# Start of the first FFN up-projection: finer-grained loading and splitting of the first weight unit and first activation blocks, plus a TensorE warm-up

A Trainium2 kernel in raw Bass, reviewed for correctness before it was run.

## The reference

~~~python
import jax, jax.numpy as jnp
from jax import lax
import numpy as np
D_MODEL = 2048
BATCH = 1
SEQ = 256
DEPTH = 1
N_HEADS = 16
HEAD_DIM = 128
ATTN_WIDTH = N_HEADS * HEAD_DIM
MOBA_BLOCK = 256
MOBA_TOPK = 3
Q_CHUNK = 64
CONV_WIDTH = 1024
CONV_KERNEL = 31
D_FF = 5632
LN_EPS = 1e-5
DN_ALPHA = (2 * DEPTH) ** 0.25
DN_BETA = (8 * DEPTH) ** -0.25
IN_SPLITS = [ATTN_WIDTH, ATTN_WIDTH, ATTN_WIDTH, 2 * CONV_WIDTH, D_MODEL, D_MODEL]
IN_COLS = sum(IN_SPLITS)
kernel_name = "moba_conformer_gated_hybrid_deepnorm"
def alibi_slopes():
    return jnp.asarray(np.array([2.0 ** (-8.0 * (h + 1) / N_HEADS) for h in range(N_HEADS)], dtype=np.float32))
def layer_norm(x, g, b):
    xf = x.astype(jnp.float32)
    mu = jnp.mean(xf, -1, keepdims=True)
    var = jnp.mean(jnp.square(xf - mu), -1, keepdims=True)
    return ((xf - mu) * lax.rsqrt(var + LN_EPS)).astype(x.dtype) * g + b
def swiglu(x, wg, wu, wd):
    return (jax.nn.silu(x @ wg) * (x @ wu)) @ wd
def moba_attention(q, k, v):
    B, H, S, Dh = q.shape
    L = MOBA_BLOCK
    nb = -(-S // L)
    pad = ((0, 0), (0, 0), (0, nb * L - S), (0, 0))
    kp = jnp.pad(k, pad)
    vp = jnp.pad(v, pad)
    k_blk = kp.reshape(B, H, nb, L, Dh)
    v_blk = vp.reshape(B, H, nb, L, Dh)
    k_mean = jnp.mean(k_blk.astype(jnp.float32), axis=3)
    q_blk = jnp.arange(S) // L
    gate = jnp.einsum('bhsd,bhnd->bhsn', q.astype(jnp.float32), k_mean)
    past = jnp.arange(nb)[None, :] < q_blk[:, None]
    gate = jnp.where(past, gate, -jnp.inf)
    n_sel = min(MOBA_TOPK, nb)
    _, sel_idx = lax.top_k(gate, n_sel)
    sel_valid = jnp.arange(n_sel)[None, :] < q_blk[:, None]
    scale = HEAD_DIM ** -0.5
    slopes = alibi_slopes()
    sl4 = slopes.reshape(1, H, 1, 1)
    sl5 = slopes.reshape(1, H, 1, 1, 1)
    bi = jnp.arange(B)[:, None, None, None]
    hi = jnp.arange(H)[None, :, None, None]
    def chunk(c):
        t0 = c * Q_CHUNK
        t = t0 + jnp.arange(Q_CHUNK)
        q_c = lax.dynamic_slice_in_dim(q, t0, Q_CHUNK, axis=2)
        idx_c = lax.dynamic_slice_in_dim(sel_idx, t0, Q_CHUNK, axis=2)
        val_c = lax.dynamic_slice_in_dim(sel_valid, t0, Q_CHUNK, axis=0)
        k_sel = k_blk[bi, hi, idx_c]
        v_sel = v_blk[bi, hi, idx_c]
        s_sel = idx_c[..., None] * L + jnp.arange(L)
        sc_sel = jnp.einsum('bhqd,bhqnld->bhqnl', q_c, k_sel).astype(jnp.float32) * scale
        sc_sel = sc_sel - sl5 * (t[:, None, None] - s_sel).astype(jnp.float32)
        sc_sel = jnp.where(val_c[:, :, None], sc_sel, -jnp.inf)
        own0 = (t0 // L) * L
        k_own = lax.dynamic_slice_in_dim(kp, own0, L, axis=2)
        v_own = lax.dynamic_slice_in_dim(vp, own0, L, axis=2)
        s_own = own0 + jnp.arange(L)
        sc_own = jnp.einsum('bhqd,bhld->bhql', q_c, k_own).astype(jnp.float32) * scale
        sc_own = sc_own - sl4 * (t[:, None] - s_own[None, :]).astype(jnp.float32)
        sc_own = jnp.where(s_own[None, :] <= t[:, None], sc_own, -jnp.inf)
        scores = jnp.concatenate([sc_sel.reshape(B, H, Q_CHUNK, n_sel * L), sc_own], axis=-1)
        p = jax.nn.softmax(scores, axis=-1)
        p_sel = p[..., :n_sel * L].reshape(B, H, Q_CHUNK, n_sel, L).astype(v.dtype)
        p_own = p[..., n_sel * L:].astype(v.dtype)
        return (jnp.einsum('bhqnl,bhqnld->bhqd', p_sel, v_sel)
                + jnp.einsum('bhql,bhld->bhqd', p_own, v_own))
    outs = lax.map(chunk, jnp.arange(S // Q_CHUNK))
    return outs.transpose(1, 2, 0, 3, 4).reshape(B, H, S, Dh)
def conformer_conv(u, w_dw, b_dw, ln_g, ln_b, w_pw2):
    a, g = jnp.split(u, 2, axis=-1)
    h = a * jax.nn.sigmoid(g)
    h = lax.conv_general_dilated(h, w_dw, window_strides=(1,), padding=[(CONV_KERNEL - 1, 0)],
                                 dimension_numbers=('NWC', 'WIO', 'NWC'),
                                 feature_group_count=CONV_WIDTH) + b_dw
    h = jax.nn.silu(layer_norm(h, ln_g, ln_b))
    return h @ w_pw2
def token_mixer(h, w_in, conv_dw, conv_db, conv_ln_g, conv_ln_b, w_conv_out, w_attn_out, w_out):
    B, S, _ = h.shape
    z = h @ w_in
    q, k, v, u, ga, gc = jnp.split(z, list(np.cumsum(IN_SPLITS)[:-1]), axis=-1)
    to_heads = lambda t: t.reshape(B, S, N_HEADS, HEAD_DIM).transpose(0, 2, 1, 3)
    o = moba_attention(to_heads(q), to_heads(k), to_heads(v))
    y_attn = o.transpose(0, 2, 1, 3).reshape(B, S, ATTN_WIDTH) @ w_attn_out
    y_conv = conformer_conv(u, conv_dw, conv_db, conv_ln_g, conv_ln_b, w_conv_out)
    merged = jax.nn.sigmoid(ga) * y_attn + jax.nn.sigmoid(gc) * y_conv
    return merged @ w_out
def setup_inputs(seed: int = 0) -> dict:
    key = jax.random.key(seed)
    ks = jax.random.split(key, 24)
    f32 = jnp.float32
    nrm = lambda k, shape, s: jax.random.normal(k, shape, f32) * s
    gain = lambda k, n: 1.0 + nrm(k, (DEPTH, n), 0.02)
    bias = lambda k, n: nrm(k, (DEPTH, n), 0.02)
    return {
        "x": jax.random.normal(ks[0], (BATCH, SEQ, D_MODEL), f32),
        "ln1_g": gain(ks[1], D_MODEL), "ln1_b": bias(ks[2], D_MODEL),
        "ffn1_wg": nrm(ks[3], (DEPTH, D_MODEL, D_FF), D_MODEL ** -0.5),
        "ffn1_wu": nrm(ks[4], (DEPTH, D_MODEL, D_FF), D_MODEL ** -0.5),
        "ffn1_wd": nrm(ks[5], (DEPTH, D_FF, D_MODEL), DN_BETA * D_FF ** -0.5),
        "w_in": nrm(ks[6], (DEPTH, D_MODEL, IN_COLS), D_MODEL ** -0.5),
        "conv_dw": nrm(ks[7], (DEPTH, CONV_KERNEL, 1, CONV_WIDTH), CONV_KERNEL ** -0.5),
        "conv_db": bias(ks[8], CONV_WIDTH),
        "conv_ln_g": gain(ks[9], CONV_WIDTH), "conv_ln_b": bias(ks[10], CONV_WIDTH),
        "w_conv_out": nrm(ks[11], (DEPTH, CONV_WIDTH, D_MODEL), DN_BETA * CONV_WIDTH ** -0.5),
        "w_attn_out": nrm(ks[12], (DEPTH, ATTN_WIDTH, D_MODEL), DN_BETA * ATTN_WIDTH ** -0.5),
        "w_out": nrm(ks[13], (DEPTH, D_MODEL, D_MODEL), DN_BETA * D_MODEL ** -0.5),
        "ln2_g": gain(ks[14], D_MODEL), "ln2_b": bias(ks[15], D_MODEL),
        "ffn2_wg": nrm(ks[16], (DEPTH, D_MODEL, D_FF), D_MODEL ** -0.5),
        "ffn2_wu": nrm(ks[17], (DEPTH, D_MODEL, D_FF), D_MODEL ** -0.5),
        "ffn2_wd": nrm(ks[18], (DEPTH, D_FF, D_MODEL), DN_BETA * D_FF ** -0.5),
        "ln3_g": gain(ks[19], D_MODEL), "ln3_b": bias(ks[20], D_MODEL),
    }
def reference(x, ln1_g, ln1_b, ffn1_wg, ffn1_wu, ffn1_wd, w_in, conv_dw, conv_db, conv_ln_g, conv_ln_b,
              w_conv_out, w_attn_out, w_out, ln2_g, ln2_b, ffn2_wg, ffn2_wu, ffn2_wd, ln3_g, ln3_b):
    h = x
    for l in range(DEPTH):
        h = layer_norm(DN_ALPHA * h + 0.5 * swiglu(h, ffn1_wg[l], ffn1_wu[l], ffn1_wd[l]), ln1_g[l], ln1_b[l])
        mix = token_mixer(h, w_in[l], conv_dw[l], conv_db[l], conv_ln_g[l], conv_ln_b[l],
                          w_conv_out[l], w_attn_out[l], w_out[l])
        h = layer_norm(DN_ALPHA * h + mix, ln2_g[l], ln2_b[l])
        h = layer_norm(DN_ALPHA * h + 0.5 * swiglu(h, ffn2_wg[l], ffn2_wu[l], ffn2_wd[l]), ln3_g[l], ln3_b[l])
    return h
_drawn_inputs = setup_inputs
def setup_inputs(seed=0):
    import zlib
    import numpy as np
    out = dict(_drawn_inputs(seed))
    spreads = {}
    factors = {'ln1_g': 2.681,
     'ln1_b': 2.69,
     'conv_db': 8.0,
     'conv_ln_g': 160.699,
     'conv_ln_b': 168.867,
     'ln2_g': 2.757,
     'ln2_b': 2.718,
     'ln3_g': 24.644,
     'ln3_b': 24.365}
    for name, (base, spread) in spreads.items():
        noise = np.random.default_rng([zlib.crc32(name.encode()), seed]).standard_normal(out[name].shape)
        drawn = base * np.exp(spread * noise) if base else spread * noise
        out[name] = __import__('jax').numpy.asarray(drawn.astype(out[name].dtype))
    for name, factor in factors.items():
        out[name] = (out[name] * factor).astype(out[name].dtype)
    return out
~~~

## The kernel before

This version passed the check below.

Parts that the change does not touch are left out, as marked.

~~~python
from contextlib import ExitStack
import numpy as np
import concourse.bass as bass
from concourse import mybir
F32 = mybir.dt.float32
F32R = mybir.dt.float32r
ACT = mybir.ActivationFunctionType
ALU = mybir.AluOpType
AX_X = mybir.AxisListType.X
P = 128
D = 2048
T = 256
TT = T // P
FF = 5632
H = 16
DH = 128
CC = 1024
TAPS = 31
PAD = TAPS - 1
EPS = 1e-5
ALPHA = 2.0 ** 0.25
SCALE = DH ** -0.5
COLS = 512
UK = 2
UNIT = UK * COLS
RAW = 4
SPLIT = 8
GROUP = 4
KD = D // P
UD = KD // UK
KF = FF // P
UF = KF // UK
KC = CC // P
UC = KC // UK
NFF = FF // COLS
ND = D // COLS
BLK = COLS // P
HG = 4
NG = H // HG
NORM_ORDER = ((0, 0), (0, 1), (1, 0), (1, 1), (0, 2), (0, 3), (1, 2), (1, 3))
START = ((slice(0, 2), (0,)), (slice(2, 4), (1,)), (slice(4, 8), (2, 3)), (slice(8, 12), (4, 5)),
         (slice(12, 16), (6, 7)))
SC = 3 * P
class Segment:
    def __init__(self, before, n, chunks, iters):
        self.n, self.chunks, self.iters = n, chunks, iters
        if before is None:
            self.unit0, self.chunk0, self.raw0, self.split0, self.loads0 = 0, 0, 0, 0, [0] * RAW
        else:
            b = before
            self.unit0 = b.unit0 + b.n * b.iters
            self.chunk0 = b.chunk0 + b.chunks * b.iters
            self.raw0, self.split0 = (b.raw0 + b.n) % RAW, (b.split0 + b.n) % SPLIT
            self.loads0 = [x + y * b.iters for x, y in zip(b.loads0, b.loads_per_iteration())]
    def loads_per_iteration(self):
        return [sum(self.raw(j) == s for j in range(self.n)) for s in range(RAW)]
    def raw(self, j):
        return (self.raw0 + j) % RAW
    def split(self, j):
        return (self.split0 + j) % SPLIT
    def unit(self, i, j):
        return self.n * i + (self.unit0 + j)
    def loaded(self, i, j):
        s = self.raw(j)
        earlier = sum(self.raw(k) == s for k in range(j))
        return 16 * self.loads_per_iteration()[s] * i + 16 * (self.loads0[s] + earlier + 1)
    def before(self, i, j, slots):
        back = slots
        if self.n % slots and not (isinstance(i, int) and i == 0):
            back = self.n % slots if j < self.n % slots else self.n % slots + slots
            if j >= slots:
                back = slots
        v = self.unit(i, j) + 1 - back
        return None if isinstance(v, int) and v <= 0 else v
    def chunk(self, i, c):
        return self.chunks * i + (self.chunk0 + c)
def segments():
    up1 = Segment(None, 2 * UD, 2, NFF)
    down1 = Segment(up1, UF, 1, ND)
    conv_in = Segment(down1, 4 * UD, 4, 1)
    first_q = Segment(conv_in, UD, 1, 1)
# ... lines 82 to 89 left out
def build(nc, stream, xT, x, ln, conv_ln, conv_w, conv_b, consts, out):
    up1, down1, conv_in, first_q, heads, gates, attn_out, conv_out, mix_out, up2, down2 = segments()
    ctx = ExitStack()
    with ctx:
# ... lines 94 to 123 left out
        assert top[0] <= nc.sbuf_usable_end, (top[0], nc.sbuf_usable_end)
        x_stage = place("x_stage", [P, KD, T], at=hid_at)
        ln_gb = {0: place("ln1_gb", [P, 2, D], at=hid_at)}
        ln_gb[2] = ln_gb[0]
        at = [hid_at]
        def mix(name, shape, dt=F32):
            t = place(name, shape, dt, at=at[0])
            at[0] += 4 * int(np.prod(shape[1:]))
            return t
        sig = mix("sig", [P, 2 * ND, TT, COLS])
# ... lines 134 to 144 left out
        pT = place("pT", [P, HG, SC], at=gc_at + 4 * HG * SC)
        cacc = place("cacc", [P, 2, T], at=gc_at + 8 * HG * SC)
        ln_gb[1] = place("ln2_gb", [P, 2, D], at=gc_at)
        cT_hi = place("cT_hi", [P, KC, T], F32R, at=x_at)
        cT_lo = place("cT_lo", [P, KC, T], F32R, at=x_at + 4 * KC * T)
        ct = place("ct", [P, TT, CC], at=x_at + 8 * KC * T)
        cgb = place("cgb", [P, 2, CC], at=x_at + 8 * KC * T + 4 * TT * CC)
        acc = ctx.enter_context(nc.psum_tensor("acc", [P, 4, COLS], F32))
        tb = ctx.enter_context(nc.psum_tensor("tb", [P, 4, COLS], F32))
        def sem(name):
            return ctx.enter_context(nc.semaphore(name))
        raw_loaded = [sem(f"raw_loaded{s}") for s in range(RAW)]
        hi_ready = sem("hi_ready")
        lo_ready = sem("lo_ready")
        unit_used = sem("unit_used")
        tile0_full = sem("tile0_full")
        acc_out = [sem("acc_out0"), sem("acc_out1")]
        tr_full = sem("tr_full")
        lhs_hi = sem("lhs_hi")
        lhs_lo = sem("lhs_lo")
        x_loaded = [sem(f"x_loaded{q}") for q in range(len(START))]
        res_loaded = sem("res_loaded")
        ident_loaded = sem("ident_loaded")
        gb_loaded = sem("gb_loaded")
        cgb_loaded = sem("cgb_loaded")
        alibi_loaded = sem("alibi_loaded")
        cw_loaded = sem("cw_loaded")
        half_ready = sem("half_ready")
        ln_step = sem("ln_step")
        var_ready = sem("var_ready")
        rstd_ready = sem("rstd_ready")
        ln_ready = sem("ln_ready")
        ch_ready = sem("ch_ready")
        conv_step = sem("conv_step")
        qk_ready = sem("qk_ready")
        s_ready = sem("s_ready")
        smax_ready = sem("smax_ready")
        exp_ready = sem("exp_ready")
        p_ready = sem("p_ready")
        pT_ready = sem("pT_ready")
        silu_ready = sem("silu_ready")
        gated = sem("gated")
        merged = sem("merged")
        stored = sem("stored")
        u0_down1 = NFF
        u0_conv = u0_down1 + ND
        u0_q = u0_conv + 2
        u0_heads = u0_q + 1
        u1_heads = NFF + 2
        u0_gates = u0_heads + 2 * NG
        u1_attn = u1_heads + 2 * NG
        u0_convo = u0_gates + ND - 1
        u0_mix = u0_convo + ND
        u0_up2 = u0_mix + ND
        u1_up2 = u1_attn + ND
        u0_down2 = u0_up2 + NFF
        b_up1 = len(START)
        b_ln1 = b_up1 + 2 * NFF
        b_heads = b_ln1 + 8
        b_convt = b_heads + 2 * NG
        b_merge = b_convt + 4
        b_ln2 = b_merge + 2 * ND
        b_up2 = b_ln2 + 8
        t_up1 = 0
        t_ln1 = 2 * NFF
        t_conv = t_ln1 + 8
        t_heads = t_conv + 4
        TH = 2 + 2 + HG + HG + 2
        t_convo = t_heads + TH * NG
        t_convt = t_convo + 4
        t_merge = t_convt + 4
        t_ln2 = t_merge + 2 * ND
        t_up2 = t_ln2 + 8
        def f32(ap):
            return ap.bitcast(F32)
        block = ctx.enter_context(nc.Block())
        @block.sync
        def _(sp):
            def load(seg, i, j):
                v = seg.before(i, j, RAW)
                if v is not None:
                    sp.wait_ge(lo_ready, v)
                src = stream[bass.ds(seg.unit(i, j), 1)].rearrange("a p n -> p (a n)")
                sp.dma_start(raw[:, seg.raw(j)], src).then_inc(raw_loaded[seg.raw(j)], 16)
            def loads(seg, first=0):
                with sp.Fori(first, seg.iters) as i:
                    for j in range(seg.n):
                        load(seg, i, j)
            def load_once(seg):
                for j in range(seg.n):
                    load(seg, 0, j)
            def load_gb(n, dst):
                for k in range(2):
                    sp.dma_start(dst[:, k], ln[2 * n + k:2 * n + k + 1].to_broadcast([P, D])).then_inc(gb_loaded, 16)
            for q, (blocks, units) in enumerate(START):
                sp.dma_start(x_stage[:, blocks], xT[:, blocks]).then_inc(x_loaded[q], 16)
                for j in units:
                    load(up1, 0, j)
            sp.dma_start(ident[:], consts[:, 0:P]).then_inc(ident_loaded, 16)
            load(up1, 0, UD)
            sp.dma_start(res[:], x).then_inc(res_loaded, 16)
            for j in range(UD + 1, up1.n):
                load(up1, 0, j)
            loads(up1, 1)
            load_once(down1)
            loads(down1, 1)
            sp.wait_ge(unit_used, down1.unit(ND - 1, UD))
            load_gb(0, ln_gb[0])
            load_once(conv_in)
            load_once(first_q)
            sp.dma_start(alibi[:], consts[:, P:P + SC + H]).then_inc(alibi_loaded, 16)
            sp.dma_start(cw[:, 0:KC * TAPS], conv_w).then_inc(cw_loaded, 16)
            sp.dma_start(cw[:, KC * TAPS:], conv_b).then_inc(cw_loaded, 16)
            loads(heads)
            loads(gates)
            for j in range(attn_out.n):
                load(attn_out, 0, j)
            sp.wait_ge(unit_used, attn_out.unit(0, 0))
            for k in range(2):
                sp.dma_start(cgb[:, k], conv_ln[k:k + 1].to_broadcast([P, CC])).then_inc(cgb_loaded, 16)
            loads(attn_out, 1)
            load_once(conv_out)
            load_once(mix_out)
            sp.wait_ge(merged, 2 * ND)
            load_gb(1, ln_gb[1])
            loads(mix_out, 1)
            loads(up2)
            load_once(down2)
            loads(down2, 1)
            sp.wait_ge(unit_used, down2.unit(ND - 1, UD))
            load_gb(2, ln_gb[2])
            for n, (t, p) in enumerate((t, p) for t in range(TT) for p in range(ND)):
                sp.wait_ge(ln_ready, 18 + n + 1)
                cols = slice(p * COLS, (p + 1) * COLS)
                sp.dma_start(out[t * P:(t + 1) * P, cols], res[:, t, cols]).then_inc(stored, 16)
            sp.wait_ge(stored, 16 * TT * ND)
        @block.scalar
        def _(act):
            def hi(seg, i, *units):
                for j in units:
                    v = seg.before(i, j, SPLIT)
                    if v is not None:
                        act.wait_ge(unit_used, v)
                    act.wait_ge(raw_loaded[seg.raw(j)], seg.loaded(i, j))
                    act.activation(w_hi[:, seg.split(j)], raw[:, seg.raw(j)], ACT.Copy).then_inc(hi_ready, 1)
            def tile_full(seg, i, c, last, t):
                if t == 0:
                    act.wait_ge(tile0_full, seg.chunk(i, c) + 1)
                else:
                    act.wait_ge(unit_used, seg.unit(i, last) + 1)
            def block_hi(dst, bank, filled):
                act.wait_ge(tr_full, filled)
                act.activation(dst, tb[:, bank].rearrange("p (b n) -> p b n", b=BLK), ACT.Copy).then_inc(lhs_hi, 1)
            def gate(seg, i, func):
                for t in range(TT):
                    tile_full(seg, i, 0, UD - 1, t)
                    act.activation(act_sb[:, t], acc[:, t], func).then_inc(acc_out[0], 1)
            def after_norm(seg, t0):
                def piece_hi(n):
                    t, p = NORM_ORDER[n]
                    block_hi(xT_hi[:, BLK * p:BLK * (p + 1), t * P:(t + 1) * P], 2 * t + p % 2, t0 + n + 1)
                hi(seg, 0, 0, 1, 2, 3)
                piece_hi(0)
# ... lines 308 to 316 left out
                piece_hi(6)
                piece_hi(7)
            def hidden_hi(i, t0):
                for t in range(TT):
                    block_hi(hT_hi[:, bass.ds(BLK * i, BLK), t * P:(t + 1) * P], t, 2 * i + (t0 + t + 1))
            def up(seg, i, t0, start):
                if start is None:
                    hi(seg, i, 0, 1, 2, 3, 4, 5, 6, 7)
                    hidden_hi(i - 1, t0)
                else:
                    start()
                hi(seg, i, 8, 9, 10, 11)
                gate(seg, i, ACT.Silu)
                hi(seg, i, 12, 13, 14, 15)
            def down(seg, t0):
                hi(seg, 0, *range(8))
                hidden_hi(NFF - 1, t0)
                hi(seg, 0, *range(8, UF))
                with act.Fori(1, ND) as i:
                    hi(seg, i, *range(UF))
            def first():
                for q, (blocks, units) in enumerate(START):
                    act.wait_ge(x_loaded[q], 16)
                    act.activation(xT_hi[:, blocks], x_stage[:, blocks], ACT.Copy).then_inc(lhs_hi, 1)
                    hi(up1, 0, *units)
            up(up1, 0, t_up1, first)
            with act.Fori(1, NFF) as i:
                up(up1, i, t_up1, None)
            down(down1, t_up1)
            def conv_block(n):
                for t in range(TT):
                    act.wait_ge(tr_full, t_conv + 2 * n + t + 1)
                    act.activation(ch[:, BLK * n:BLK * (n + 1), PAD + t * P:PAD + (t + 1) * P],
                                   tb[:, t].rearrange("p (b n) -> p b n", b=BLK), ACT.Copy).then_inc(ch_ready, 1)
            def conv_gate(c, last):
                for t in range(TT):
                    tile_full(conv_in, 0, c, last, t)
                    act.activation(act_sb[:, t], acc[:, t], ACT.Sigmoid).then_inc(acc_out[0], 1)
            after_norm(conv_in, t_ln1)
            hi(conv_in, 0, 8, 9, 10, 11)
            conv_gate(0, UD - 1)
            hi(conv_in, 0, *range(12, 24))
            conv_block(0)
# ... lines 360 to 364 left out
            with act.Fori(0, NG) as g:
                tg = TH * g + t_heads
                hi(heads, g, 0, 1, 2, 3)
                for t in range(TT):
                    if t == 0:
                        act.wait_ge(tile0_full, heads.chunk(g, 0))
                        act.wait_ge(tr_full, tg - TH + 4)
                    else:
                        act.wait_ge(unit_used, heads.unit(g, 0))
                    act.activation(act_sb[:, t], acc[:, t], ACT.Copy).then_inc(acc_out[0], 1)
                hi(heads, g, 4, 5, 6, 7)
                for t in range(TT):
                    act.wait_ge(tr_full, tg + (t + 1))
                    act.activation(qT[:, :, t * P:(t + 1) * P], tb[:, t].rearrange("p (b n) -> p b n", b=HG),
                                   ACT.Copy).then_inc(qk_ready, 1)
                hi(heads, g, 8, 9, 10, 11)
                for t in range(TT):
                    tile_full(heads, g, 0, UD - 1, t)
                    act.activation(act_sb[:, t], acc[:, 2 + t], ACT.Copy).then_inc(acc_out[1], 1)
                hi(heads, g, 12, 13, 14, 15)
                for t in range(TT):
                    act.wait_ge(tr_full, tg + (2 + t + 1))
                    act.activation(kT[:, :, t * P:(t + 1) * P], tb[:, 2 + t].rearrange("p (b n) -> p b n", b=HG),
                                   ACT.Copy).then_inc(qk_ready, 1)
                hi(heads, g, 16, 17, 18, 19)
                for t in range(TT):
                    tile_full(heads, g, 1, 2 * UD - 1, t)
                    act.activation(vt[:, t], acc[:, t], ACT.Copy).then_inc(acc_out[0], 1)
                hi(heads, g, 20, 21, 22, 23)
                act.wait_ge(smax_ready, 3 * g + 3)
# ... lines 395 to 404 left out
                for h in range(HG):
                    act.wait_ge(tr_full, tg + (8 + h + 1))
                    act.activation(pT[:, h], tb[:, h, 0:SC], ACT.Copy).then_inc(pT_ready, 1)
                for b in range(2):
                    act.wait_ge(tr_full, tg + (12 + b + 1))
                    act.activation(oT_hi[:, bass.ds(4 * g + 2 * b, 2)],
                                   tb[:, b].rearrange("p (h n) -> p h n", h=2), ACT.Copy).then_inc(lhs_hi, 1)
            def conv_out_gate(i):
                for t in range(TT):
# ... lines 414 to 456 left out
        def _(dve):
            steps = [0]
            pieces_done = [0]
            def lo(seg, i, *units):
                for j in units:
                    dve.wait_ge(hi_ready, seg.unit(i, j) + 1)
                    s = seg.split(j)
                    dve.tensor_tensor(w_lo[:, s], raw[:, seg.raw(j)], f32(w_hi[:, s]),
                                      ALU.subtract).then_inc(lo_ready, 1)
            def tile_full(seg, i, c, last, t):
                if t == 0:
# ... lines 468 to 470 left out
            def block_lo(dst, hi_part, bank, done):
                dve.wait_ge(lhs_hi, done)
                dve.tensor_tensor(dst, tb[:, bank].rearrange("p (b n) -> p b n", b=BLK), f32(hi_part),
                                  ALU.subtract).then_inc(lhs_lo, 1)
            def step(ins):
                ins.then_inc(ln_step, 1)
                steps[0] += 1
                return steps[0]
            def add_rows(t, cols, seg, i, uses):
                tile_full(seg, i, 0, seg.n - 1, t)
                dve.scalar_tensor_tensor(out=res[:, t, cols], in0=res[:, t, cols], scalar=ALPHA, in1=acc[:, t],
                                         op0=ALU.mult, op1=ALU.add).then_inc(acc_out[0], 1)
            def row_stats(t, c, cols, use):
                dve.wait_ge(acc_out[0], 2 * use + t + 1)
                return dve.bn_stats(stats[:, t, c], res[:, t, cols])
# ... lines 486 to 490 left out
            def norm_pieces(t, pieces, gb):
# ... lines 492 to 500 left out
                for p, mark in zip(pieces, marks):
                    cols = slice(p * COLS, (p + 1) * COLS)
                    dve.wait_ge(ln_step, mark)
                    dve.scalar_tensor_tensor(out=res[:, t, cols], in0=act_sb[:, p % 2], scalar=rstd[:, t],
                                             in1=gb[:, 1, cols], op0=ALU.mult, op1=ALU.add).then_inc(ln_ready, 1)
            last_cols = slice((ND - 1) * COLS, D)
            def norm(seg, u0, n, b0, nxt):
# ... lines 508 to 541 left out
            def hidden(seg, i, last, use):
                for t in range(TT):
                    dve.wait_ge(acc_out[0], 2 * use + (t + 1))
                    tile_full(seg, i, 1, last, t)
                    dve.scalar_tensor_tensor(out=act_sb[:, t], in0=act_sb[:, t], scalar=0.5, in1=acc[:, 2 + t],
                                             op0=ALU.mult, op1=ALU.mult).then_inc(acc_out[1], 1)
            def hidden_lo(i, b0):
                for t in range(TT):
                    rows = slice(t * P, (t + 1) * P)
                    block_lo(hT_lo[:, bass.ds(BLK * i, BLK), rows], hT_hi[:, bass.ds(BLK * i, BLK), rows], t,
                              2 * i + (b0 + t + 1))
            def up(seg, u0, b0, start):
                start()
                lo(seg, 0, *range(8, 16))
# ... lines 556 to 560 left out
                    lo(seg, i, *range(8, 16))
            def down(seg, before, u_up, u0, b0):
                lo(seg, 0, 0, 1, 2, 3)
                hidden(before, NFF - 1, 2 * UD - 1, u_up + NFF - 1)
                lo(seg, 0, 4, 5, 6, 7)
                hidden_lo(NFF - 1, b0)
                lo(seg, 0, *range(8, UF))
                with dve.Fori(1, ND) as i:
                    rows_before(seg, i, u0, lambda: lo(seg, i, 0, 1), lambda: lo(seg, i, 2, 3, 4))
                    lo(seg, i, *range(5, UF))
            def rows_before(seg, i, u0, ahead, between):
                cols = bass.ds(COLS * (i - 1), COLS)
                ahead()
                add_rows(0, cols, seg, i - 1, None)
                between()
                dve.wait_ge(acc_out[0], 2 * i + (2 * u0 - 1))
                dve.bn_stats(stats[:, 0, bass.ds(i - 1, 1)].rearrange("p a b -> p (a b)"), res[:, 0, cols])
                add_rows(1, cols, seg, i - 1, None)
                dve.wait_ge(acc_out[0], 2 * i + 2 * u0)
                dve.bn_stats(stats[:, 1, bass.ds(i - 1, 1)].rearrange("p a b -> p (a b)"), res[:, 1, cols])
            def first():
                for q, (blocks, units) in enumerate(START):
                    dve.wait_ge(lhs_hi, q + 1)
                    dve.tensor_tensor(xT_lo[:, blocks], x_stage[:, blocks], f32(xT_hi[:, blocks]),
                                      ALU.subtract).then_inc(lhs_lo, 1)
                    lo(up1, 0, *units)
            up(up1, 0, b_up1, first)
            dve.wait_ge(res_loaded, 16)
            down(down1, up1, 0, u0_down1, b_up1)
            norm(down1, u0_down1, 0, b_ln1, conv_in)
            def conv_value(c, last, use):
                for t in range(TT):
                    dve.wait_ge(acc_out[0], 2 * use + t + 1)
                    tile_full(conv_in, 0, c, last, t)
                    dve.tensor_tensor(act_sb[:, t], act_sb[:, t], acc[:, 2 + t], ALU.mult).then_inc(acc_out[1], 1)
            dve.memset(ch[:, :, 0:PAD], 0.0).then_inc(conv_step, 2)
            lo(conv_in, 0, *range(8, 20))
            conv_value(1, 2 * UD - 1, u0_conv)
            lo(conv_in, 0, *range(20, 32))
            lo(first_q, 0, 0, 1, 2, 3)
            conv_value(3, 4 * UD - 1, u0_conv + 1)
            lo(first_q, 0, 4, 5, 6, 7)
            dve.wait_ge(ch_ready, 4)
            dve.wait_ge(cw_loaded, 32)
            dve.wait_ge(alibi_loaded, 16)
            NT = 2 * TAPS
            with dve.Fori(0, NG) as g:
                tg = TH * g + t_heads
                def taps(first, count):
                    for n in range(first, min(first + count, NT)):
# ... lines 611 to 614 left out
                        if j == 0:
                            ins = dve.tensor_scalar(cacc[:, k], rows, w, cw[:, bass.ds(2 * g + (KC * TAPS + k), 1)],
                                                    ALU.mult, ALU.add)
                        else:
                            ins = dve.scalar_tensor_tensor(out=rows if j == TAPS - 1 else cacc[:, k], in0=rows,
                                                           scalar=w, in1=cacc[:, k], op0=ALU.mult, op1=ALU.add)
                        ins.then_inc(conv_step, 1)
# ... lines 622 to 624 left out
                for h in range(HG):
                    dve.wait_ge(tr_full, tg + (4 + h + 1))
                    dve.scalar_tensor_tensor(out=pr[:, h], in0=alibi[:, 0:SC],
                                             scalar=alibi[:, bass.ds(HG * g + (SC + h), 1)],
                                             in1=tb[:, h, 0:SC], op0=ALU.mult, op1=ALU.add).then_inc(s_ready, 1)
                dve.wait_ge(s_ready, HG * g + HG)
                dve.tensor_reduce(smax[:, 0:HG], pr[:, :, 0:P], AX_X, ALU.max).then_inc(smax_ready, 1)
# ... lines 632 to 650 left out
                for b in range(2):
                    two = bass.ds(4 * g + 2 * b, 2)
                    dve.wait_ge(lhs_hi, 2 * g + (b_heads + b + 1))
                    dve.tensor_tensor(oT_lo[:, two], tb[:, b].rearrange("p (h n) -> p h n", h=2), f32(oT_hi[:, two]),
                                      ALU.subtract).then_inc(lhs_lo, 1)
            with dve.Fori(0, ND - 1) as i:
                lo(gates, i, *range(UD))
# ... lines 658 to 723 left out
            with dve.Fori(1, ND) as i:
                rows_before(mix_out, i, u0_mix, lambda: lo(mix_out, i, 0, 1, 2, 3), lambda: None)
                lo(mix_out, i, 4, 5, 6, 7)
            up(up2, u0_up2, b_up2, lambda: norm(mix_out, u0_mix, 1, b_ln2, up2))
            down(down2, up2, u0_up2, u0_down2, b_up2)
            use = u0_down2 + ND - 1
# ... lines 730 to 746 left out
                nc.gpsimd.tensor_tensor(rstd[:, n % TT], var_eps[:, n % TT], minus_half[:],
                                        ALU.pow).then_inc(rstd_ready, 1)
        @block.tensor
        def _(pe):
            def product(out_ap, x, k, rows, s, b, begin, end):
                cols = slice(b * COLS, (b + 1) * COLS)
                pe.matmul(out_ap, x[0][:, k, rows], w_hi[:, s, cols], start=begin, stop=False)
                pe.matmul(out_ap, x[0][:, k, rows], w_lo[:, s, cols], start=False, stop=False)
                return pe.matmul(out_ap, x[1][:, k, rows], w_hi[:, s, cols], start=False, stop=end)
            def groups_of(n):
                size = (n - 1) % GROUP + 1
                return [range(0, size)] + [range(j, j + GROUP) for j in range(size, n, GROUP)]
            def chunk(seg, i, j0, n, pair, x, use, groups=None, after={}, ready={}):
                for units in groups or groups_of(n):
                    for t in range(TT):
                        rows = slice(t * P, (t + 1) * P)
                        if units[0] == 0:
                            v = 2 * use + (t - 1)
                            if not (isinstance(v, int) and v <= 0):
                                pe.wait_ge(acc_out[pair], v)
                        for j in units:
                            if t == 0:
                                pe.wait_ge(lo_ready, seg.unit(i, j0 + j) + 1)
                            if (j, t) in ready:
                                ready[(j, t)]()
                            for b in range(UK):
                                mm = product(acc[:, 2 * pair + t], x, UK * j + b, rows, seg.split(j0 + j), b,
                                             j == 0 and b == 0, j == n - 1 and b == UK - 1)
                            if t == 1:
                                mm.then_inc(unit_used, 1)
                            elif j == n - 1:
                                mm.then_inc(tile0_full, 1)
                            if (j, t) in after:
                                after[(j, t)]()
            def rows_out(seg, u0, x, behind_last, tail):
                g = groups_of(seg.n)
                with pe.Fori(1, ND) as i:
                    chunk(seg, i - 1, 0, seg.n, 0, x, i + (u0 - 1), groups=g[-tail:])
                    chunk(seg, i, 0, seg.n, 0, x, i + u0, groups=g[:-tail])
                chunk(seg, ND - 1, 0, seg.n, 0, x, u0 + ND - 1, groups=[range(g[-tail][0], seg.n)], after=behind_last)
            def turn(bank, blocks):
                for n, b in enumerate(blocks):
                    mm = pe.transpose(tb[:, bank, n * P:(n + 1) * P], b, ident[:])
                mm.then_inc(tr_full, 1)
            def turn_act(bank, t):
                turn(bank, [act_sb[:, t, n * P:(n + 1) * P] for n in range(BLK)])
            xT = (xT_hi, xT_lo)
            hT = (hT_hi, hT_lo)
            oT = (oT_hi, oT_lo)
            cT = (cT_hi, cT_lo)
            def wait_lhs(n):
                return lambda: pe.wait_ge(lhs_lo, n)
            def turn_hidden(i, u1, b0):
                for t in range(TT):
                    pe.wait_ge(acc_out[1], 2 * i + (2 * u1 + t + 1))
                    pe.wait_ge(lhs_lo, 2 * i + (b0 + t - 1))
                    turn_act(t, t)
            def up(seg, u0, u1, b0, after, ready):
                chunk(seg, 0, 0, UD, 0, xT, u0, after=after, ready=ready)
                chunk(seg, 0, UD, UD, 1, xT, u1)
                with pe.Fori(1, NFF) as i:
                    chunk(seg, i, 0, UD, 0, xT, i + u0, after={(3, 0): lambda: turn_hidden(i - 1, u1, b0)})
                    chunk(seg, i, UD, UD, 1, xT, i + u1)
            def down(seg, u0, u1, b0, behind_last, tail):
                chunk(seg, 0, 0, UF, 0, hT, u0, groups=groups_of(UF)[:-tail],
                      ready={(0, 0): wait_lhs(b0 + 2 * (NFF - 1))},
                      after={(groups_of(UF)[0][-1], 1): lambda: turn_hidden(NFF - 1, u1, b0)})
                pe.wait_ge(lhs_lo, b0 + 2 * NFF)
                rows_out(seg, u0, hT, behind_last, tail)
            def turn_piece(n, r0, b0):
                t, p = NORM_ORDER[n]
                pe.wait_ge(ln_ready, r0 + n + 1)
                pe.wait_ge(lhs_lo, b0 if n < 4 else b0 + n - 3)
                turn(2 * t + p % 2, [res[:, t, p * COLS + k * P:p * COLS + (k + 1) * P] for k in range(BLK)])
            def turns_before(seg, r0, b0):
                return {(seg.n - 2, 1): lambda: turn_piece(0, r0, b0), (seg.n - 1, 1): lambda: turn_piece(1, r0, b0)}
            def turns_behind(r0, b0):
                places = [(2, 0), (3, 0), (1, 1), (2, 1), (6, 0), (7, 0)]
                after = {at: (lambda n=n: turn_piece(n, r0, b0)) for n, at in enumerate(places, 2)}
                needed = [(0, 0), (2, 0), (0, 1), (2, 1), (4, 0), (6, 0), (4, 1), (6, 1)]
                return after, {at: wait_lhs(b0 + n + 1) for n, at in enumerate(needed)}
            up(up1, 0, 0, b_up1, {}, {(units[0], 0): wait_lhs(q + 1) for q, (_, units) in enumerate(START)})
            pe.wait_ge(ident_loaded, 16)
            down(down1, u0_down1, 0, b_up1, turns_before(down1, 0, b_ln1), 1)
            def turn_conv(n):
                for t in range(TT):
                    pe.wait_ge(acc_out[1], 2 * (NFF + n) + t + 1)
                    if n == 1:
                        pe.wait_ge(ch_ready, t + 1)
                    turn_act(t, t)
            after, ready = turns_behind(0, b_ln1)
            chunk(conv_in, 0, 0, UD, 0, xT, u0_conv, after=after, ready=ready)
            chunk(conv_in, 0, UD, UD, 1, xT, NFF)
            chunk(conv_in, 0, 2 * UD, UD, 0, xT, u0_conv + 1, after={(3, 0): lambda: turn_conv(0)})
            chunk(conv_in, 0, 3 * UD, UD, 1, xT, NFF + 1)
            chunk(first_q, 0, 0, UD, 0, xT, u0_q, after={(3, 0): lambda: turn_conv(1)})
            pe.wait_ge(ch_ready, 4)
            with pe.Fori(0, NG) as g:
                def turn_q():
                    for t in range(TT):
                        pe.wait_ge(acc_out[0], 2 * (2 * g) + (2 * u0_heads + t - 1))
                        pe.wait_ge(lhs_lo, 2 * g + b_heads)
                        turn_act(t, t)
                def turn_k():
# ... lines 851 to 853 left out
                def scores():
                    pe.wait_ge(qk_ready, 4 * g + 4)
                    for h in range(HG):
                        pe.matmul(tb[:, h, 0:P], qT[:, h, 0:P], kT[:, h, 0:P], start=True, stop=True)
                        pe.matmul(tb[:, h, P:SC], qT[:, h, P:T], kT[:, h, :], start=True,
                                  stop=True).then_inc(tr_full, 1)
                def turn_p():
                    pe.wait_ge(p_ready, (2 * HG + 1) * g + (2 * HG + 1))
                    for h in range(HG):
                        turn(h, [pr[:, h, n * P:(n + 1) * P] for n in range(3)])
                def outputs():
                    pe.wait_ge(pT_ready, HG * g + HG)
                    for h in range(HG):
                        o = tb[:, h // 2, (h % 2) * T:(h % 2 + 1) * T]
                        cols = slice(h * DH, (h + 1) * DH)
                        pe.matmul(o, vt[:, 0, cols], pT[:, h, 0:T], start=True, stop=False)
                        mm = pe.matmul(o[:, P:T], vt[:, 1, cols], pT[:, h, T:SC], start=False, stop=True)
                        if h % 2 == 1:
                            mm.then_inc(tr_full, 1)
                chunk(heads, g, 0, UD, 1, xT, 2 * g + u1_heads, after={(3, 0): turn_q})
                chunk(heads, g, UD, UD, 0, xT, 2 * g + u0_heads, after={(3, 0): turn_k, (7, 0): scores})
                chunk(heads, g, 2 * UD, UD, 1, xT, 2 * g + (u1_heads + 1))
                chunk(heads, g, 3 * UD, UD, 0, xT, 2 * g + (u0_heads + 1), after={(3, 0): turn_p, (3, 1): outputs})
# ... lines 877 to 892 left out
            def turn_merged(c):
                for t in range(TT):
                    pe.wait_ge(merged, 2 * c + t + 1)
                    if c >= 2:
                        pe.wait_ge(lhs_lo, b_merge + 2 * (c - 2) + t + 1)
                    turn(2 * (c % 2) + t, [sig[:, c, t, n * P:(n + 1) * P] for n in range(BLK)])
            for c in range(ND):
                chunk(conv_out, 0, c * UC, UC, 0, cT, u0_convo + c, ready={(0, 0): wait_lhs(b_merge)} if c == 0 else {},
                      after={(3, 0): lambda: turn_merged(c - 1)} if c else {})
            chunk(mix_out, 0, 0, UD, 0, oT, u0_mix, groups=groups_of(UD)[:1], ready={(0, 0): wait_lhs(b_merge + 4)},
                  after={(3, 0): lambda: turn_merged(ND - 1)})
            pe.wait_ge(lhs_lo, b_ln2)
            rows_out(mix_out, u0_mix, oT, turns_before(mix_out, 10, b_ln2), 1)
            after, ready = turns_behind(10, b_ln2)
# ... lines 907 to 942 left out
def kernel(**inputs):
# ... lines 944 to 958 left out
    args = [nc.dram_tensor(f"in_{n}", a.shape, mybir.dt.from_np(a.dtype), kind="ExternalInput").ap()
            for n, a in arrays.items()]
    out = nc.dram_tensor("out_0", (T, D), F32, kind="ExternalOutput").ap()
# ... lines 962 to 965 left out
~~~

## The change

The change shortens the time before TensorE does useful work. The first weight unit and the first two blocks of x are now loaded, copied to the high part and split into the low part one half at a time, so the first product can begin once the first half is ready. While those first loads are in flight, TensorE runs two matmuls on a zeroed buffer into a transpose bank that is not yet in use, so that its clock has begun to warm up. The counts of `lhs_hi` and `lhs_lo` are rebased through `b_up1`.

~~~diff
--- before.py
+++ after.py
@@ -37,10 +37,10 @@
 BLK = COLS // P
 HG = 4
 NG = H // HG
 NORM_ORDER = ((0, 0), (0, 1), (1, 0), (1, 1), (0, 2), (0, 3), (1, 2), (1, 3))
-START = ((slice(0, 2), (0,)), (slice(2, 4), (1,)), (slice(4, 8), (2, 3)), (slice(8, 12), (4, 5)),
-         (slice(12, 16), (6, 7)))
+START = ((slice(2, 4), (1,)), (slice(4, 8), (2, 3)), (slice(8, 12), (4, 5)), (slice(12, 16), (6, 7)))
+WARM = 2
 SC = 3 * P
 class Segment:
     def __init__(self, before, n, chunks, iters):
         self.n, self.chunks, self.iters = n, chunks, iters
@@ -162,8 +162,13 @@
         tr_full = sem("tr_full")
         lhs_hi = sem("lhs_hi")
         lhs_lo = sem("lhs_lo")
         x_loaded = [sem(f"x_loaded{q}") for q in range(len(START))]
+        x_first = [sem(f"x_first{k}") for k in range(UK)]
+        half_loaded = sem("half_loaded")
+        half_hi = sem("half_hi")
+        half_lo = sem("half_lo")
+        zeros_ready = sem("zeros_ready")
         res_loaded = sem("res_loaded")
         ident_loaded = sem("ident_loaded")
         gb_loaded = sem("gb_loaded")
         cgb_loaded = sem("cgb_loaded")
@@ -197,9 +202,9 @@
         u0_mix = u0_convo + ND
         u0_up2 = u0_mix + ND
         u1_up2 = u1_attn + ND
         u0_down2 = u0_up2 + NFF
-        b_up1 = len(START)
+        b_up1 = len(START) + UK
         b_ln1 = b_up1 + 2 * NFF
         b_heads = b_ln1 + 8
         b_convt = b_heads + 2 * NG
         b_merge = b_convt + 4
@@ -235,8 +240,13 @@
                     load(seg, 0, j)
             def load_gb(n, dst):
                 for k in range(2):
                     sp.dma_start(dst[:, k], ln[2 * n + k:2 * n + k + 1].to_broadcast([P, D])).then_inc(gb_loaded, 16)
+            for k in range(UK):
+                cols = slice(k * COLS, (k + 1) * COLS)
+                sp.dma_start(x_stage[:, k], xT[:, k]).then_inc(x_first[k], 16)
+                sp.dma_start(raw[:, 0, cols], stream[0, :, cols]).then_inc(
+                    half_loaded if k == 0 else raw_loaded[0], 16)
             for q, (blocks, units) in enumerate(START):
                 sp.dma_start(x_stage[:, blocks], xT[:, blocks]).then_inc(x_loaded[q], 16)
                 for j in units:
                     load(up1, 0, j)
@@ -334,8 +344,15 @@
                 hi(seg, 0, *range(8, UF))
                 with act.Fori(1, ND) as i:
                     hi(seg, i, *range(UF))
             def first():
+                for k in range(UK):
+                    cols = slice(k * COLS, (k + 1) * COLS)
+                    act.wait_ge(x_first[k], 16)
+                    act.activation(xT_hi[:, k], x_stage[:, k], ACT.Copy).then_inc(lhs_hi, 1)
+                    act.wait_ge(half_loaded if k == 0 else raw_loaded[0], 16)
+                    act.activation(w_hi[:, 0, cols], raw[:, 0, cols], ACT.Copy).then_inc(
+                        half_hi if k == 0 else hi_ready, 1)
                 for q, (blocks, units) in enumerate(START):
                     act.wait_ge(x_loaded[q], 16)
                     act.activation(xT_hi[:, blocks], x_stage[:, blocks], ACT.Copy).then_inc(lhs_hi, 1)
                     hi(up1, 0, *units)
@@ -578,10 +595,18 @@
                 add_rows(1, cols, seg, i - 1, None)
                 dve.wait_ge(acc_out[0], 2 * i + 2 * u0)
                 dve.bn_stats(stats[:, 1, bass.ds(i - 1, 1)].rearrange("p a b -> p (a b)"), res[:, 1, cols])
             def first():
+                dve.memset(act_sb[:], 0.0).then_inc(zeros_ready, 1)
+                for k in range(UK):
+                    cols = slice(k * COLS, (k + 1) * COLS)
+                    dve.wait_ge(lhs_hi, k + 1)
+                    dve.tensor_tensor(xT_lo[:, k], x_stage[:, k], f32(xT_hi[:, k]), ALU.subtract).then_inc(lhs_lo, 1)
+                    dve.wait_ge(half_hi if k == 0 else hi_ready, 1)
+                    dve.tensor_tensor(w_lo[:, 0, cols], raw[:, 0, cols], f32(w_hi[:, 0, cols]),
+                                      ALU.subtract).then_inc(half_lo if k == 0 else lo_ready, 1)
                 for q, (blocks, units) in enumerate(START):
-                    dve.wait_ge(lhs_hi, q + 1)
+                    dve.wait_ge(lhs_hi, UK + q + 1)
                     dve.tensor_tensor(xT_lo[:, blocks], x_stage[:, blocks], f32(xT_hi[:, blocks]),
                                       ALU.subtract).then_inc(lhs_lo, 1)
                     lo(up1, 0, *units)
             up(up1, 0, b_up1, first)
@@ -764,13 +789,17 @@
                             v = 2 * use + (t - 1)
                             if not (isinstance(v, int) and v <= 0):
                                 pe.wait_ge(acc_out[pair], v)
                         for j in units:
-                            if t == 0:
+                            halves = seg is up1 and isinstance(i, int) and i == 0 and j0 + j == 0
+                            if t == 0 and not halves:
                                 pe.wait_ge(lo_ready, seg.unit(i, j0 + j) + 1)
                             if (j, t) in ready:
                                 ready[(j, t)]()
                             for b in range(UK):
+                                if halves and t == 0:
+                                    pe.wait_ge(lhs_lo, b + 1)
+                                    pe.wait_ge(half_lo if b == 0 else lo_ready, 1)
                                 mm = product(acc[:, 2 * pair + t], x, UK * j + b, rows, seg.split(j0 + j), b,
                                              j == 0 and b == 0, j == n - 1 and b == UK - 1)
                             if t == 1:
                                 mm.then_inc(unit_used, 1)
@@ -824,9 +853,12 @@
                 places = [(2, 0), (3, 0), (1, 1), (2, 1), (6, 0), (7, 0)]
                 after = {at: (lambda n=n: turn_piece(n, r0, b0)) for n, at in enumerate(places, 2)}
                 needed = [(0, 0), (2, 0), (0, 1), (2, 1), (4, 0), (6, 0), (4, 1), (6, 1)]
                 return after, {at: wait_lhs(b0 + n + 1) for n, at in enumerate(needed)}
-            up(up1, 0, 0, b_up1, {}, {(units[0], 0): wait_lhs(q + 1) for q, (_, units) in enumerate(START)})
+            pe.wait_ge(zeros_ready, 1)
+            for _ in range(WARM):
+                pe.matmul(tb[:, 0], act_sb[:, 1, 0:P], act_sb[:, 0], start=True, stop=True)
+            up(up1, 0, 0, b_up1, {}, {(units[0], 0): wait_lhs(UK + q + 1) for q, (_, units) in enumerate(START)})
             pe.wait_ge(ident_loaded, 16)
             down(down1, u0_down1, 0, b_up1, turns_before(down1, 0, b_ln1), 1)
             def turn_conv(n):
                 for t in range(TT):
~~~

## The check

The check is the build for the chip, then a run in the instruction-level simulator with its race detector on. The run must end, and the outputs must be finite and agree with the reference within bounds. The ways it can end:

A. it passes
B. a data race: two accesses to the same memory (SBUF, PSUM or DRAM) that nothing orders, a PSUM bank conflict among them
C. a semaphore race: a wait that different increments can meet, or an increment or clear that is not ordered with a wait and can change what the wait sees
D. deadlock or hang: instructions wait on each other for ever, whether the build finds the cycle, the simulator stops, or the run times out
E. NaN or inf turns up in an output or on the way
F. wrong values: finite, but they differ from the reference by more than the check allows
G. a read of memory that was never written or still holds another tile's data, or an access out of bounds
H. the build refuses the kernel: no space, an operand or instruction that the hardware rules do not allow, or a check of the builder such as low-precision accumulation
I. the chip stops the program with an error

## The review, before the run

**Raw slot 0 (riskiest).**
- The halves arrive by two DMAs. The first counts on `half_loaded`, the second on `raw_loaded[0]`, 16 each.
- ACT waits for each before its own half: `act.wait_ge(half_loaded if k == 0 else raw_loaded[0], 16)`.
- `raw_loaded[0]` still gains 16 for unit 0. Unit 4 expects `loaded(0, 4)` = 16·(0+1+1) = 32, which holds.
- Unit 4 overwrites the slot after `lo_ready >= 1`, which the second half's subtract raises. The first half's subtract raises only `half_lo`, which SP does not wait on.
- That subtract is earlier in the same in-order DVE queue, so its read is finished by then. The kernel already relies on this order: `rows_before` issues `bn_stats` with no increment, and the norm uses the result later.
- ACT's reads are ordered through `half_hi` and `hi_ready`, which DVE waits on before each subtract.
- No two DMAs in flight for this slot share a semaphore. Unit 4 is issued only after ACT has passed the wait for 16.

**w_hi, w_lo, xT_hi and xT_lo for unit 0.**
- PE skips the whole-unit wait only when `halves` is true. It then waits per `b` for `lhs_lo >= b + 1` and for `half_lo` or `lo_ready >= 1`.
- Product `b` reads x block `UK*0+b` and column half `b`, which are exactly the parts those waits cover. The high parts are covered transitively.
- At t=1 nothing new is needed. ACT and DVE writing half 1 while PE reads half 0 touch disjoint bytes.
- `seg is up1 and isinstance(i, int) and i == 0 and j0 + j == 0` excludes up2, the Fori trips and the second chunk (j0 = 8).

**Counts.**
- `lhs_hi` and `lhs_lo` now total 2 + 4 = 6, and `b_up1 = len(START) + UK` = 6.
- The PE `ready` map is unit 1→3, 2→4, 4→5, 6→6. This matches DVE's `UK + q + 1` order and the x blocks 2–3, 4–7, 8–11 and 12–15.
- Later bases derive from `b_up1`. `turn_hidden(0)` wants at least 5 and 6, both reached.
- `hi_ready` and `lo_ready` still rise once for unit 0, so every `unit + 1` wait holds.

**Deadlock.**
- SP first blocks at unit 4, on `lo_ready >= 1`. Everything that needs has been issued: two x blocks and two halves.
- Unit 5 needs unit 1 and x blocks 2–3. Unit 6 needs unit 2 and x blocks 4–7. All are issued earlier.
- ACT and DVE follow the same order. DVE's memset waits on nothing, so PE's `zeros_ready` wait is met.

**Warm-up.**
- `act_sb` is fully written before PE reads it: `dve.memset(act_sb[:], 0.0).then_inc(zeros_ready, 1)`.
- The next writer is ACT's Silu in `gate`. It follows `tile0_full`, raised by a later PE matmul, so both the memset and the PE reads come before it.
- The output `tb[:, 0]` is 512 fp32 columns, one bank, which the Trainium skill's "PSUM — Partial Sum Buffer" gives as the limit for one matmul.
- The two matmuls, and the later transposes into that bank, are all PE writes in program order. ACT reads the bank only after `tr_full`, so there is no bank conflict.
- Each warm-up matmul has `start=True, stop=True`, so no group stays open and no stale value is added. Zeros cannot produce NaN.
- `act_sb` already feeds PE transposes, and fp32 matmuls into `tb` are used in `scores`.

**Shapes and space.**
- `x_stage[:, k]` and `xT[:, k]` are [128, 256]. `stream[0, :, cols]` and `raw[:, 0, cols]` are [128, 512].
- There is no new SBUF or PSUM buffer, and only six more semaphores net.

**Numerics.** The product order and the values are unchanged.

**Least trust:** the reload of raw slot 0, because it depends on DVE completion order between two different semaphores. The precedent in the kernel closes it.

Chances: A 92%, B 3%, C 1%, D 1%, E 0.5%, F 0.5%, G 0.5%, H 1%, I 0.5%.

Forecast: A.

## The result

The version passed the check. It also gave the right result on a Trainium2 chip.

## Which parts matter

Each of these was run through the same check:

- the change without its part at lines 338 to 583 (from `for q, (blocks, units) in enumerate(START):`) of the kernel before: deadlocked ("DeadlockException: Deadlock detected! / simulate(): machine quiescent with 30 timeline(s) still parked — deadlock: /   core 0 I-10286: parked on DeviceAcquire { device: Engine { engine: Pool, component: WAIT_STAGE }, role: OTHER, parts: DeviceParts { mask: 65535, mode: 0 } }")
- the change without its part at lines 773 to 828 (from `mm = product(acc[:, 2 * pair + t], x, UK * j + b, rows, seg.split(j0 +`) of the kernel before: read memory that it had not written, or went out of bounds ("RuntimeError: Attempt to read data for sbuf tensor xT_hi_53 (id: 10) accessed memory that's uninitialized")

## Why

**What the full run shows.** The version ran to the end with the race detector on, and its outputs agreed with the reference. The orderings below are read from the code. Two runs with parts left out bear on some of them.

**PE against unit 0.** PE drops the whole-unit wait through `if t == 0 and not halves:` and replaces it, for each half `b`, with `pe.wait_ge(lhs_lo, b + 1)` and `pe.wait_ge(half_lo if b == 0 else lo_ready, 1)`. Product `b` reads x block `b` and column half `b`, which are the parts those waits cover. The high parts follow by chain: ACT raises `lhs_hi` and `half_hi` or `hi_ready`, DVE waits on them, and PE waits on DVE. The first group holds units 0 to 3, with all of t=0 before t=1, so t=1 needs no new wait.

The run without the part from `mm = product(` onward lost these waits, the warm-up and the `UK + q + 1` map, but kept `not halves`. Unit 0 is no longer in `START`, so no wait guarded it at all. It failed on "sbuf tensor xT_hi_53 (id: 10) accessed memory that's uninitialized". Dropping the old wait therefore needs other waits in its place, here the new ones. The run removed them together and does not say which is indispensable.

**The work of ACT and DVE.** PE's `pe.wait_ge(zeros_ready, 1)` now stands ahead of all its other work. Its only increment is on `dve.memset(act_sb[:], 0.0)`, the first line of DVE's `first()`, which waits on nothing. The run without the ACT and DVE parts removed that increment and the only one on `half_lo`. It deadlocked with 30 timelines parked. By the code PE waits at its first line for a signal that no instruction gives, so this is a missing producer and not a cycle. The message names a parked Pool timeline and no semaphore, so that link is a reading of the code.

**Raw slot 0.** The first half counts on `half_loaded` and the second on `raw_loaded[0]`, so unit 0 still adds 16 and unit 4 still waits for 32. Counting both halves on `raw_loaded[0]` would reach 32 before unit 4 had landed, and ACT could copy unit 0 again (not run). The Trainium skill's "DMA: Bandwidth & Descriptors" warns against two DMAs in flight on one semaphore.

SP reloads the slot at `lo_ready >= 1`, raised by the second half's subtract. The first half's subtract raises `half_lo`, which SP does not wait on. Only DVE's own order covers that read, and the race detector reported nothing there. Raising `lo_ready` on the first half as well would release the reload while the second half was still needed (not run).

**Counts.** `lhs_hi` and `lhs_lo` rise 2 + 4 = 6 times, and `b_up1 = len(START) + UK` is 6. With `len(START)` alone it would be 4. DVE's first `hidden_lo` would then wait for 5 and 6 on `lhs_hi`, values already reached before ACT writes `hT_hi` (not run).

**Warm-up.** Both matmuls write `tb[:, 0]`, one bank, before any transpose uses it. The next write of `act_sb` is ACT's Silu, behind `tile0_full` from a later PE matmul.

**Not settled.** No run left out the warm-up alone or the `b_up1` change alone. Nothing shown measures time.

## On a chip

A right result on a Trainium2 chip is reported, so what stays open is margin: the reload of raw slot 0 relies on DVE finishing an earlier read before a later subtract raises `lo_ready`; the first read raises `half_lo`, but SP does not wait on it. This rests on the code. The Trainium skill's "VectorE: DVE Perf Modes" measures stale same-engine reads after writes without a semaphore, a different hazard, and says nothing of a DMA overwriting what an earlier instruction read.

## The review in hindsight

The forecast was right. The deciding steps were matching each half's waits to the block and columns that the product reads, and the count of six against `b_up1`. The two runs with parts left out show that the PE part and the ACT and DVE part are needed, each as a whole; they do not test the single waits or producers.

Two small flaws remain. The count in "only six more semaphores net" is one too many: two `x_first`, `half_loaded`, `half_hi`, `half_lo` and `zeros_ready` make six, but `x_loaded` shrinks from five to four, so the net is five. It changes nothing.

For raw slot 0 the review wrote "The precedent in the kernel closes it." The precedent, `bn_stats` feeding the norm, is a same-engine read after a write, while slot 0 is a DMA write after a DVE read. It supports trust in DVE's order only by analogy, and the norm's own lines are left out above. The clean run, not the precedent, is the evidence. Naming that place as the one deserving least trust was fair.

## What to carry to other kernels

When a coarse wait is split into finer ones, check each operand of every consumer against the finer signals, and check that every new signal has a producer; here, leaving out the part with the waits gave an uninitialised read and leaving out the part with the producers gave a deadlock. When one DMA becomes two, check that the two do not share a semaphore in flight unless the wait is for the total of both, that the old semaphore's total still fits the later waits, that with two semaphores the consumer also waits on the new one, since the old one now counts one part alone, and that whatever reloads the buffer is ordered after the readers of both parts. A deadlock message may name an engine far from the missing signal, so look in the code for a wait that nothing increments.
